# A change to a kernel

A Trainium2 kernel in raw Bass. Each change is traced through the code before it is run; then its result is given, and at the end why.

## The inputs

From the reference program:

~~~python
D_MODEL = 1024
BATCH = 1
SEQ = 256
DEPTH = 2
CHUNK = 64
D_PLE = 256
N_EVEN = (DEPTH + 1) // 2
N_ODD = DEPTH // 2
D_FF = 2816
A_HEADS = 8
A_KV_HEADS = 2
A_GROUP = A_HEADS // A_KV_HEADS
A_HEAD_DIM = 64
A_WIDTH = A_HEADS * A_HEAD_DIM
A_KV_WIDTH = A_KV_HEADS * A_HEAD_DIM
A_WINDOW = 128
A_PREV_CHUNKS = A_WINDOW // CHUNK
B_WIDTH = 512
B_BLOCKS = 8
B_BLOCK = B_WIDTH // B_BLOCKS
B_CONV = 4
RG_C = 8.0
AB_PROJ = A_WIDTH + 2 * A_KV_WIDTH + 2 * B_WIDTH
C_HEADS = 8
C_HEAD_DIM = 128
C_WIDTH = C_HEADS * C_HEAD_DIM
C_CONV = 4
C_PROJ = 4 * C_WIDTH + 2 * C_HEADS
DN_ALPHA = (2.0 * DEPTH) ** 0.25
DN_BETA = (8.0 * DEPTH) ** -0.25
LN_EPS = 1e-5
NORM_EPS = 1e-6
NEG = -1e30
GRID_W = 64
CTX_LEN = 256
HEAD_DIM = 64
A_GROUP_2 = A_HEADS // A_KV_HEADS
B_HEADS = 8
NA_ROWS = 8
NA_COLS = 16
Q_BLOCK = 128
ROPE_THETA = 10000.0
MLA_HEADS = 16
MLA_Q_LORA = 768
MLA_KV_LORA = 256
MLA_NOPE_DIM = 64
MLA_ROPE_DIM = 32
MLA_V_DIM = 64
CONV_WIDTH = 3
N_MOD = 6
EPS = 1e-6
def setup_inputs(seed=0):
    out = dict(first_inputs(seed))
    for name, value in second_inputs(seed + 1).items():
        if name != "x":
            out[name + "_2"] = value
    return out
def setup_inputs(seed=0):
    import zlib
    import numpy as np
    out = dict(_drawn_inputs(seed))
    spreads = {}
    factors = {'ple_bg': 8.0,
     'a_sinks': 8.0,
     'b_conv_b': 5.25,
     'b_ba': 8.0,
     'b_bx': 8.0,
     'c_norm_g': 8.0,
     'ctx_2': 5.83,
     'l0_q_gain_2': 8.0,
     'l0_k_gain_2': 8.0,
     'l0_rpb_2': 27.446,
     'l0_ln1_b_2': 2.795,
     'l0_conv_b_2': 8.0,
     'l0_ln2_b_2': 2.795,
     'l1_cq_gain_2': 8.0,
     'l1_ckv_gain_2': 8.0,
     'l1_w_uq_2': 5.629,
     'l1_ln1_b_2': 2.929,
     'l1_conv_b_2': 36.611,
     'l1_ln2_b_2': 2.867}
    for name, (base, spread) in spreads.items():
        noise = np.random.default_rng([zlib.crc32(name.encode()), seed]).standard_normal(out[name].shape)
        drawn = base * np.exp(spread * noise) if base else spread * noise
        out[name] = jnp.asarray(drawn.astype(out[name].dtype))
    for name, factor in factors.items():
        out[name] = (out[name] * factor).astype(out[name].dtype)
    return out
~~~

## The kernel

This version passes the check below. Parts that the changes do not touch are left out, as marked.

~~~python
from contextlib import ExitStack
import numpy as np
import concourse.bass as bass
from concourse import mybir
F32 = mybir.dt.float32
F32R = mybir.dt.float32r
ACT = mybir.ActivationFunctionType
ALU = mybir.AluOpType
AX = mybir.AxisListType
P = 128
D = 1024
KC = D // P
T = 256
# ... lines 14 to 63 left out
SECTIONS = ([("ffn1_0", 33), ("ab_in", 7), ("alibi", 2), ("ab_out", 4), ("ffn2_0", 33), ("ple_p_0", 1), ("ple_g_0", 4), ("ffn1_1", 33),
             ("c_k", 1), ("c_g", 1), ("c_k", 3), ("c_v", 4), ("c_q", 4), ("c_z", 4), ("c_out", 4), ("ffn2_1", 33), ("ple_p_1", 1),
# ... lines 66 to 73 left out
SPLIT = {"ab_in": [0, 1, 2, 3, 4, 5], "ab_out": [0, 1, 2, 3], "ple_g_0": [0, 1, 2, 3], "ple_g_1": [0, 1, 2, 3],
         **{name: [0, 1, 2, 3] for name in ("c_k", "c_v", "c_q", "c_z", "c_out")}}
# ... lines 76 to 82 left out
TILE0 = {}
# ... lines 84 to 86 left out
def _plan():
    raw = ffn = proj = 0
    for name, count in SECTIONS:
        n0 = len(LOADS)
        if name == "l0_ffn":
            FIRST["l0"], TILE0["l0"] = n0, len(TILES)
            t0, load = len(TILES), n0
            for k in range(NPAIR):
                slots, down = [load, load + 1], load + 2
                LOADS.extend(ROW[name] + r for r in (2 * k, 2 * k + 1, 2 * NPAIR + k, 3 * NPAIR + k))
                FREED.extend(("wl", t0 + 5 * k + 3 + j) for j in range(2))
# ... lines 98 to 107 left out
            for j in range(2):
                for k in range(NPAIR):
                    if k % 2 == 0:
                        LOADS.append(ROW[name] + 4 * NPAIR + k // 2)
                        FREED.append(("wl", t0 + (5 + j) * NPAIR + min(k + 1, NPAIR - 1) + 1))
# ... lines 113 to 120 left out
        if count == 3 * NPAIR:
            key, at = FFNS[ffn], []
            FIRST[key], TILE0[key] = n0, len(TILES)
            for j in range(count):
                at.append(len(LOADS))
                LOADS.append(ROW[name] + j)
                FREED.append(("wl", TILE0[key] + 6 * (j // 3) + (2, 5, 6)[j % 3]))
# ... lines 128 to 138 left out
        if j0 == 0:
            FIRST[name] = n0
            TILE0[name], RAW0[name] = len(TILES), raw
        for j in range(j0, j0 + count):
            AT[name, j] = n0 + j - j0
            LOADS.append(ROW[name] + j)
            if j in SPLIT.get(name, ()):
# ... lines 146 to 149 left out
                FREED.append(("wl", len(TILES)))
            elif name in ("alibi", "rpb"):
# ... lines 152 to 155 left out
    first, last, both = TILE0["c_k"], TILE0["c_out"] + 8, TILE0["l0"]
    turn = {"ffn1_1": 0, "ffn2_1": 4, "l1": 0}
    gate = TILE0["ple_g_1"]
    for i in range(len(TILES)):
        name = max((k for k in reversed(TILE0) if TILE0[k] <= i), key=TILE0.get)
        if name == "ple_g_1":
            BUF.append((4, 5, 2, 3, 4, 5, 0, 1)[i - gate])
        elif first <= i < last:
            BUF.append((i - first) % 4)
        elif both <= i < both + 7 * NPAIR:
            BUF.append((i - both) % 4)
        else:
            BUF.append((i - TILE0[name] + turn[name]) % NB if name in turn else i % NB)
        PREV.append(max((j for j in range(i) if BUF[j] == BUF[i]), default=None))
NB = 6
_plan()
LNS = ["ffn1_0", "ab", "ffn2_0", "ffn1_1", "c", "ffn2_1", "l0_1x", "l0_1c", "l0_2x", "l0_2c", "l1_1", "l1_2"]
Z0 = {"ffn1_0": 0, "ab": 8, "ffn2_0": 16, "ffn1_1": 24, "c": 32, "ffn2_1": 40, "l0_1x": 48, "l0_1c": 56, "l0_2": 64,
      "l1_1": 80, "l1_2": 88}
# ... lines 175 to 180 stand in the diff
CENTRED = LNS[6:10]
LN_GB = {name: (f"ln_g{k // 3}{k % 3}", f"ln_b{k // 3}{k % 3}") for k, name in enumerate(LNS[0:6])}
LN_COLS = ["l0_1", "l0_2", "l1_1"]
X_MADE = ["ffn1_0", "ffn1_1"]
# ... lines 185 to 190 left out
XSPLITS = ["ffn1_0", "ab", "ab2", "ffn2_0", "ple0", "ffn1_1", "c", "c2", "ffn2_1", "ple1", "l0_x", "l0_c", "l1"]
# ... lines 192 to 200 left out
    def at(self, name):
        return self.sem, self.names.index(name) + 1
    def end(self):
        return self.sem, len(self.names)
def build_program(nc, wstream, params, consts, xin, cin, pin, wab, crow, out):
    with ExitStack() as top:
# ... lines 207 to 209 left out
        def put(name, shape, dtype=F32, over=None):
            size = 4 * int(np.prod(shape))
            if over is None:
                at = place[0]
                place[0] += -(-size // 32) * 32
                assert place[0] <= nc.sbuf_usable_end, (name, place[0], nc.sbuf_usable_end)
            else:
                base, off = over
                at, room = spots[base]
                assert off + size <= room, (name, off, size, room)
                at += off
            spots[name] = (at, size)
            return nc.alloc_sbuf_tensor_at(name, [P] + list(shape), dtype, offset=at)
        spots = {}
        ring = put("ring", [RING, SLOT])
        XH = put("XH", [8192])
        X, H = put("X", [2, KC, T], over=("XH", 0)), put("H", [2, KC, T], over=("XH", 16384))
        xc = put("xc", [2, KC, 2, T], F32R, ("XH", 0))
        xc_whole = put("xc_whole", [2, KC, 2, T], over=("XH", 0))
        Z = put("Z", [2, KC, T])
        big = put("big", [17408])
        wh = put("wh", [NB, KC, P], F32R, ("big", 0))
        wl = put("wl", [NB, KC, P], F32R, ("big", 24576))
        xs = put("xs", [KC, 2, T], F32R, ("big", 49152))
# ... lines 234 to 253 left out
        ada_out = put("ada_out", [D], over=("free", 0))
        ps = top.enter_context(nc.psum_tensor("ps", [P, 8, 512], F32))
        def const(name):
            return CN[:, CCOL[name]:CCOL[name] + dict(CONSTS)[name]]
# ... lines 258 to 264 stand in the diff
        in_params, in_x0, in_consts, in_p, in_ctx, in_wab, out_done = (
            sem(n) for n in ("in_params", "in_x_first", "in_consts", "in_p", "in_ctx", "in_wab", "out_done"))
        in_x = [in_x0] + [sem(f"in_x_pair{q}") for q in (1, 2, 3)]
        slot_loaded = [sem(f"slot_loaded{i}") for i in range(RING)]
# ... lines 269 to 272 left out
        x_high, x_low = sem("x_high_done"), sem("x_low_done")
# ... lines 274 to 295 left out
        signal = {"wl": low_part, "pj": proj_done, "gu": gate_up_done, "dn": down_done, "ada": ada_done,
# ... lines 297 to 314 left out
        def parts_of(i):
            hi, lo = (fwh, fwl) if TILE0["l0"] <= i < TILE0["l1"] else (wh, wl)
            return hi[:, BUF[i], :, :], lo[:, BUF[i], :, :]
        def act_high(i):
            act.wait_ge(*loaded(TILES[i][0]))
            if PREV[i] is not None:
                name, value = TAKEN[PREV[i]]
                act.wait_ge(signal[name], value)
            act.activation(parts_of(i)[0], tile_of(i), ACT.Copy).then_inc(high_part, 1)
        def dve_low(i):
            hi, lo = parts_of(i)
            dve.wait_ge(high_part, i + 1)
            dve.tensor_tensor(lo, tile_of(i), hi.bitcast(F32), ALU.subtract).then_inc(low_part, 1)
        def act_high_half(i, h):
# ... lines 329 to 333 left out
            act.activation(parts_of(i)[0][:, c, :], tile_of(i)[:, c, :], ACT.Copy).then_inc(high_part if h else first_high, 1)
        def dve_low_half(i, h):
# ... lines 336 to 338 left out
            dve.tensor_tensor(lo[:, c, :], tile_of(i)[:, c, :], hi[:, c, :].bitcast(F32),
                              ALU.subtract).then_inc(low_part if h else first_low, 1)
        def act_xhigh(src):
            for c in range(0, KC, 2):
                act.activation(xs[:, c:c + 2, 0, :], src[:, c:c + 2, :], ACT.Copy).then_inc(x_high, 1)
        def dve_xlow(name, src):
            k = 4 * XSPLITS.index(name)
            for q in range(4):
                c = slice(2 * q, 2 * q + 2)
                dve.wait_ge(x_high, k + q + 1)
                dve.tensor_tensor(xs[:, c, 1, :], src[:, c, :], xs[:, c, 0, :].bitcast(F32),
# ... lines 350 to 375 stand in the diff
            return 4 * XSPLITS.index(name)
        def tile_done(i):
            name, value = TAKEN[i]
# ... lines 379 to 381 left out
        def act_cond_silu(j, load):
            act.wait_ge(in_cond[j], 16 * load)
            act.activation(cond[j][:, :], cond[j][:, :], ACT.Silu).then_inc(cond_ready[j], 1)
# ... lines 385 to 422 left out
        def ln_half(name):
            return LN_HALF.get(name, 0)
        def ln_banks(name):
            return LN_BANKS.get(name, (4, 5))
# ... lines 427 to 433 left out
        def x_target(name, part, c):
            if name in ("l0_1x", "l0_1c"):
                return xc[:, ln_half(name), c, part, :]
            return xs[:, c, part, :]
# ... lines 438 to 445 left out
        def pe_mean(name):
            for q in range(4):
                pe.wait_ge(*paired(name, q))
                mm = pe.matmul(row(ln_banks(name)[0]), mean, ln_scratch(name)[0][:, q, :], start=(q == 0), stop=(q == 3))
            mm.then_inc(mean_done, 1)
        def pe_variance(name):
            for q in range(4):
                pe.wait_ge(squares_paired, 4 * CENTRED.index(name) + q + 1)
                mm = pe.matmul(row(ln_banks(name)[1]), mean, ln_scratch(name)[1][:, 2 * q, :], start=(q == 0),
                               stop=(q == 3))
            mm.then_inc(var_done, 1)
        def pe_moments(name):
            i, (sums, sq) = LNS.index(name), ln_scratch(name)
            for q in range(4):
                pe.wait_ge(*paired(name, q))
                mm = pe.matmul(row(4), mean, sums[:, q, :], start=(q == 0), stop=(q == 3))
                if q < 2:
                    pe.wait_ge(squared, 4 * i + q + 1)
                    for c in (2 * q, 2 * q + 1):
                        pe.matmul(row(5), mean, sq[:, c, :], start=(c == 0), stop=False)
            mm.then_inc(mean_done, 1)
            for q in (2, 3):
                pe.wait_ge(two_squares, 2 * MOMENTS.index(name) + q - 1)
                mm = pe.matmul(row(5), mean, sq[:, 2 * q, :], start=False, stop=(q == 3))
            mm.then_inc(var_done, 1)
        def pe_busy(n, b):
            for _ in range(n):
                pe.matmul(row(b), ident, CN[:, CCOL["cosA"]:CCOL["cosA"] + T], start=True, stop=True, skip_group_check=True)
# ... lines 474 to 494 left out
        def dve_centre(name, q):
# ... lines 496 to 498 left out
            dve.tensor_tensor(z, z, spread(row(ln_banks(name)[0])), ALU.subtract).then_inc(centred, 1)
# ... lines 500 to 511 left out
        def dve_less_mean(name, q):
            dve.wait_ge(squared, 4 * LNS.index(name) + q + 1)
            z = z_pair(name, q)
            dve.tensor_tensor(z, z, spread(row(4)), ALU.subtract).then_inc(less_mean, 1)
# ... lines 516 to 523 left out
        def dve_low_of_gained(name, q):
            dve.wait_ge(x_high, x_parts(X_AFTER[name]) + q + 1)
# ... lines 526 to 529 left out
            low.then_inc(x_low, 1)
# ... lines 531 to 534 left out
        def dve_modulated_low(name, q):
# ... lines 536 to 541 left out
            dve.wait_ge(x_high, x_parts(X_AFTER[name]) + q + 1)
            dve.wait_ge(low_whole, 8 * k + 2 * q + 2)
            c = slice(2 * q, 2 * q + 2)
            dve.tensor_tensor(x_target(name, 1, c), x_whole(name, c), x_target(name, 0, c).bitcast(F32),
                              ALU.subtract).then_inc(x_low, 1)
# ... lines 547 to 566 left out
        def dve_moments(name):
# ... lines 568 to 573 left out
            dve.tensor_tensor(lnv[:, 0:T], row(5), rstd[:, 0:T], ALU.subtract).then_inc(var_ready, 1)
# ... lines 575 to 604 left out
        def act_factor(name):
            i, eps = LNS.index(name), int(LNS.index(name) >= 6)
            if name in CENTRED:
                act.wait_ge(var_done, i + 1)
                act.activation(lnv[:, 0:T], row(ln_banks(name)[1]), ACT.Ln, bias=ln_eps[:, eps:eps + 1]).then_inc(ln_done, 1)
# ... lines 610 to 614 left out
        def act_x_high(name, c):
# ... lines 616 to 622 left out
            if c % 2:
                h.then_inc(x_high, 1)
        def act_layer_norm(name):
            act.preload_act_table_set("natural_log_exp_and_others")
            act_moments(name)
            act_factor(name)
            for c in range(KC):
                act_x_high(name, c)
        def act_moments(name):
# ... lines 632 to 634 left out
            act.activation(rstd[:, 0:T], row(4), ACT.Square).then_inc(square_of_mean, 1)
        def x_normed(name):
            return x_done, 8 * (X_MADE.index(name) + 1)
        def act_scale(name, halves=slice(0, 1)):
            if name in X_AFTER.values():
                act.wait_ge(x_high, x_parts(name) + 4)
            act.activation(Z[:, halves, :, :], X[:, halves, :, :], ACT.Copy, scale=ALPHA).then_inc(z_scaled, 1)
        def act_residual_of_gained(name, c0, c1):
            act.wait_ge(*x_split(name))
            act.wait_ge(x_high, x_parts(name) + 4)
# ... lines 645 to 649 left out
        def act_residual(name, c0=0, c1=KC):
            n, j = LN_COLS.index(name[0:4]), ln_half(name)
            if name in X_AFTER:
                act.wait_ge(*x_split(X_AFTER[name]))
                act.wait_ge(x_high, x_parts(X_AFTER[name]) + 4)
# ... lines 655 to 672 left out
        def pe_ffn(f, name):
# ... lines 674 to 686 left out
            def gate_up_first():
# ... lines 688 to 691 left out
                for c in range(KC):
                    if f == 0 and c == 4:
                        pe.wait_ge(low_part, 2)
                    if c % 2 == 0:
                        pe.wait_ge(x_low, x_parts(name) + c // 2 + 1)
# ... lines 697 to 716 left out
        def act_ffn(f, name, src, conv=None, ahead=0, after=()):
# ... lines 718 to 720 left out
            else:
                for q in range(4):
                    c = slice(2 * q, 2 * q + 2)
                    act.wait_ge(in_x[q], 16)
                    act.activation(xs[:, c, 0, :], src[:, c, :], ACT.Copy).then_inc(x_high, 1)
# ... lines 726 to 732 left out
            def hidden(t):
                n, k, gate = NT * f + t, t % 4, ps[:, 4 + t % 4, 0:T]
                act.wait_ge(gate_up_done, n + 1)
                if conv is None:
                    act.activation(sg[:, k, :], gate, ACT.Silu).then_inc(silu_done, 1)
                else:
# ... lines 739 to 742 left out
                    act.activation(sg[:, k, :], cg[:, k, :], ACT.Silu).then_inc(silu_done, 1)
                act.wait_ge(hidden_done, n + 1)
                act.activation(hh[:, t % 2, :], hT[:, k, :], ACT.Copy).then_inc(hidden_high, 1)
# ... lines 746 to 775 left out
        def dve_ffn(f, name, src, coef, conv=None, ahead=0, after=(), beside=None):
            i0 = TILE0[name]
            if f == 0:
                for q in range(4):
                    c = slice(2 * q, 2 * q + 2)
                    dve.wait_ge(x_high, q + 1)
                    dve.tensor_tensor(xs[:, c, 1, :], src[:, c, :], xs[:, c, 0, :].bitcast(F32), ALU.subtract).then_inc(x_low, 1)
# ... lines 783 to 785 left out
            def hidden(t):
# ... lines 787 to 799 left out
                dve.tensor_tensor(hl[:, t % 2, :], hT[:, k, :], hh[:, t % 2, :].bitcast(F32),
                                  ALU.subtract).then_inc(hidden_low, 1)
# ... lines 802 to 828 left out
        def pe_raw_tiles(section, first, n_tiles, kc, rhs, N, bank, per_slot=2, M=P):
# ... lines 830 to 938 left out
        def act_attention(*parts, beside=()):
            steps, base = att_steps(parts)
            n = len(steps)
            for i in range(n + 3):
                j = i - 2
                if 0 <= j < n:
                    if j >= 2:
                        act.wait_ge(valued, base + j - 1)
                    for h in range(2):
                        act.wait_ge(transposed, 2 * (base + j) + h + 1)
                        act.activation(steps[j][0]["pt"][j % 2][:, 512 * h:512 * h + 512], ps[:, 4 + h, :],
                                       ACT.Copy).then_inc(p_copied, 1)
# ... lines 951 to 1007 left out
        def pe_mixer_ab():
            t0 = TILE0["ab_in"]
            def bank(u):
# ... lines 1011 to 1033 left out
            for n in range(KC):
                i, c = TILE0["ab_out"] + n, (n + 4) % KC
                pe.wait_ge(x_low, 4 * XSPLITS.index("ab2") + n // 2 + 1)
# ... lines 1037 to 1047 left out
        def act_mixer_ab():
# ... lines 1049 to 1053 left out
            for t in range(12):
# ... lines 1055 to 1061 left out
                if t >= 8:
                    act.wait_ge(*tile_done(t0 + t))
                    act.activation(ab_q[:, t - 8, :], row(t % 4), ACT.Copy, scale=0.125).then_inc(ab_out_a, 1)
# ... lines 1065 to 1079 left out
            act.activation(ab_k[:, :], row(0), ACT.Copy).then_inc(ab_out_a, 1)
# ... lines 1081 to 1083 left out
            for tt in range(2):
                act.wait_ge(*raw_tile("ab_in", 1 + tt))
                act.activation(ab_v[:, tt, :], ps[:, 1 + tt, 0:P], ACT.Copy).then_inc(ab_out_a, 1)
            def y_high(q):
                c = slice(2 * q, 2 * q + 2)
                act.activation(xs[:, c, 0, :], ab_y[:, c, :], ACT.Copy).then_inc(x_high, 1)
# ... lines 1090 to 1105 left out
        def dve_mixer_ab():
# ... lines 1107 to 1127 left out
            for t in range(12):
# ... lines 1129 to 1134 left out
                if t < 8:
                    dve.wait_ge(*tile_done(t0 + t))
                    dst = ab_bx[:, t, 3:T + 3] if t < 4 else ab_bg[:, t - 4, :]
                    dve.tensor_copy(dst, row(t % 4)).then_inc(ab_out_v, 1)
# ... lines 1139 to 1170 left out
            def y_low(n, q):
                c = slice(2 * q, 2 * q + 2)
                dve.wait_ge(x_high, k + n + 1)
                dve.tensor_tensor(xs[:, c, 1, :], ab_y[:, c, :], xs[:, c, 0, :].bitcast(F32),
                                  ALU.subtract).then_inc(x_low, 1)
# ... lines 1176 to 1195 left out
        def dve_add_branch(section, name, t, coef, half=0):
            if t == 0:
                dve.wait_ge(z_scaled, ZIN[{"l0_1x": "even", "l0_1c": "even", "l1_1": "odd"}.get(name, name)])
            if section in SPLIT:
                dve.wait_ge(*tile_done(TILE0[section] + t))
# ... lines 1201 to 1203 left out
            dve.scalar_tensor_tensor(z, row(t % 4), coef, z, ALU.mult, ALU.add).then_inc(z_done, 1)
# ... lines 1205 to 1219 left out
        def act_ple_proj(i, part):
            for k in (2 * part, 2 * part + 1):
                act.wait_ge(*raw_tile(f"ple_p_{i}", 2 * k + 1))
                act.activation(flat(ple_pp, k), ps[:, (6, 7, 0, 1)[k], :], ACT.Copy, scale=0.5).then_inc(ple_proj, 1)
# ... lines 1224 to 1230 left out
        def act_ple(i):
            t0 = TILE0[f"ple_g_{i}"]
            def x_high_of_pair(q):
                c = slice(2 * q, 2 * q + 2)
                act.wait_ge(x_ple, 2 * q + 2)
                act.activation(xs2[:, c, 0, :], X[:, 0, c, :], ACT.Copy).then_inc(x_high, 1)
# ... lines 1237 to 1261 left out
        def dve_ple(i):
            t0 = TILE0[f"ple_g_{i}"]
            def x_low_of_pair(q):
                c = slice(2 * q, 2 * q + 2)
                dve.wait_ge(x_high, x_parts("ffn1_1") + q + 1)
                dve.tensor_tensor(xs2[:, c, 1, :], X[:, 0, c, :], xs2[:, c, 0, :].bitcast(F32),
                                  ALU.subtract).then_inc(x_low, 1)
# ... lines 1269 to 1275 left out
            for t in range(8):
# ... lines 1277 to 1284 left out
                if i == 1:
# ... lines 1286 to 1290 left out
                    for q in {5: (0,), 6: (1, 2), 7: (3,)}.get(t, ()):
# ... lines 1292 to 1310 left out
        def act_even_high(q):
# ... lines 1312 to 1314 left out
            act.activation(e_xh[:, :, c, :], H[:, :, c, :], ACT.Copy).then_inc(e_x_high, 1)
        def dve_even_low(q):
            c = slice(2 * q, 2 * q + 2)
            dve.wait_ge(e_x_high, q + 1)
            dve.tensor_tensor(e_xl[:, :, c, :], H[:, :, c, :], e_xh[:, :, c, :].bitcast(F32),
                              ALU.subtract).then_inc(e_x_low, 1)
# ... lines 1321 to 1324 left out
        P0, PT0, c_z = (put(n, s, over=("big", o)) for n, s, o in
                        (("c_P0", [2, 8, CH], 16384), ("c_PT0", [2, 8, CH], 20480), ("c_z", [8, T], 16384)))
# ... lines 1327 to 1329 left out
        S = [None, put("c_S1", [8, P], over=("big", 40960)), put("c_S2", [8, P], over=("big", 45056)),
             put("c_S3", [8, P], over=("hsc", 0))]
        o_sq = put("c_osq", [4, 8, CH], over=("hsc", 4096))
        V, nWT, c_ksq, c_o = put("c_V", [8, 2, P], over=("H", 8192)), KB, H[:, 0], c_k
# ... lines 1334 to 1350 left out
        c_gate_v = Steps(sem("c_gate_vector"), ["eps", "b", "a", "neg", "sp", "g", "E", "eDm0", "eDm1", "gl", "b2", "left",
                                                "eD0", "eD1"])
        c_gate_a = Steps(sem("c_gate_scalar"), ["alog", "exp", "ln", "beta", "cols", "eD0", "eD1"]
                         + [f"eg{n}" for n in range(4)] + ["log", "b2", "inv"])
        c_tap, c_conv, c_silu, c_squared = (sem("c_" + n) for n in ("tap_done", "conv_done", "silu_done", "k_squared"))
        c_z_a = sem("c_z_done")
# ... lines 1357 to 1373 left out
        c_o_p = Steps(sem("c_out_tensor"), [f"o{c}" for c in range(4)] + [f"var{c}" for c in range(4)])
        c_o_a = Steps(sem("c_out_scalar"), [f"sq{c}" for c in range(4)] + [x for c in range(4) for x in (f"ln{c}", f"rn{c}")])
        c_o_v = Steps(sem("c_out_vector"), [f"r{c}" for c in range(4)] + [f"z{n}" for n in range(4)])
# ... lines 1377 to 1387 stand in the diff
                        mm = pe.matmul(ps[r, b, h * CH:h * CH + n], lhs(h, r), rhs(h, r), start=True, stop=True,
                                       skip_group_check=True)
                return mm
            def product(b, g, lhs, rhs):
                return blocks(b, lambda h, r: lhs[r, g, h, :], lambda h, r: rhs[r, g, h, :])
            def inverse(name, lhs, rhs, waits=(), bank=0):
                for g in G2:
                    for steps, step in waits:
                        pe.wait_ge(*steps.at((step, g)))
                    product(4 + 2 * g + bank, g, lhs, rhs).then_inc(*c_inv_p((name, g)))
            def flipped(name, src, waits, bank):
                for g in G2:
                    for steps, step in waits:
                        pe.wait_ge(*steps.at((step, g)))
                    blocks(4 + 2 * g + bank, lambda h, r: src[r, g, h, :],
# ... lines 1403 to 1461 left out
            def mean_of_squares(c, b):
                pe.wait_ge(c_qsq, 4)
                pe.wait_ge(*c_o_a.at(f"sq{c}"))
                pe.matmul(ps[:, b, :], ones, c_q[:, :, cs(c)], start=True, stop=False)
                pe.matmul(ps[:, b, :], ones, o_sq[:, c, :, :], start=False, stop=True).then_inc(*c_o_p(f"var{c}"))
            pe_two_tiles(t0, 0, 1, x_parts("c"))
# ... lines 1468 to 1512 left out
            inverse("PT1", P0, PT0, bank=1)
# ... lines 1514 to 1568 left out
            state_product(2)
            pe.wait_ge(c_att_v, 1)
            chunk_products(2, 1, c_q).then_inc(c_att_p, 1)
            outputs(0, 4)
# ... lines 1573 to 1595 stand in the diff
                act.wait_ge(*tile_done(t0 + t))
                act.activation(c_tile(t), row(t % 2), ACT.Copy, scale=pcol("c_cw", 72 + c_channel(t))).then_inc(c_tap, 1)
            def silu(t):
                act.wait_ge(c_conv, t + 1)
                act.activation(c_tile(t), c_tile(t), ACT.Silu).then_inc(c_silu, 1)
# ... lines 1601 to 1603 left out
            def copied(name, dst, bank):
                for g in G2:
                    act.wait_ge(*c_inv_p.at((name, g)))
                    act.activation(dst[:, g, :, :], heads_of(4 + 2 * g + bank), ACT.Copy).then_inc(*c_inv_a((name, g)))
            def square_o(c, b):
                act.wait_ge(*c_o_p.at(f"o{c}"))
                act.activation(o_sq[:, c, :, :], heads_of(b), ACT.Square, scale=P ** -0.5).then_inc(*c_o_a(f"sq{c}"))
            def norm_o(c, b):
                act.wait_ge(*c_o_p.at(f"var{c}"))
                rn = o_sq[:, c, :, :]
                act.activation(rn, heads_of(b), ACT.Ln, bias=c_eps[:, 1:2]).then_inc(*c_o_a(f"ln{c}"))
                act.wait_ge(*c_o_a.at(f"ln{c}"))
                act.activation(rn, rn, ACT.Exp, scale=-0.5).then_inc(*c_o_a(f"rn{c}"))
# ... lines 1617 to 1624 left out
            act.activation(g_e, g_e, ACT.Ln, bias=ones[:, 0:1]).then_inc(*c_gate_a("ln"))
# ... lines 1626 to 1669 left out
            act.preload_act_table_set("natural_log_exp_and_others")
# ... lines 1671 to 1673 left out
            act.activation(k_inv, k_log, ACT.Exp, scale=-1.0).then_inc(*c_gate_a("b2"))
            act.wait_ge(*c_gate_v.at("b2"))
# ... lines 1676 to 1730 left out
            for k, r in enumerate(RS):
                w = act.activation(nWT[:, :, 0, r], heads_of(4 + 2 * k), ACT.Copy)
            w.then_inc(*c_uw_a(("W", 0)))
            act_high(t0 + 27)
# ... lines 1735 to 1741 stand in the diff
                act.activation(S[1][:, QS[q], :], quad_of(5 + 2 * q), ACT.Copy).then_inc(c_s1, 1)
            act_high(t0 + 28)
            z_tile(1)
            act.wait_ge(*c_uw_p.at(("U", 1)))
            for q in G2:
                u = act.activation(V[:, QS[q], 1, :], quad_of(4 + 2 * q), ACT.Copy)
            u.then_inc(*c_uw_a(("U", 1)))
            act_high(t0 + 29)
            z_tile(2)
            act_high(t0 + 30)
            z_tile(3)
            act_high(t0 + 31)
            z_tile(4)
            act.wait_ge(c_att_p, 2)
            act.wait_ge(c_qg, 4)
            for k in range(4):
                act.activation(flat(c_q, k), flat(c_q, k), ACT.Square, scale=(P * 1e-6) ** 0.5).then_inc(c_qsq, 1)
            square_o(0, 4)
            act_high(t0 + 32)
# ... lines 1761 to 1780 stand in the diff
                act_high(i)
        def dve_mixer_c():
            t0 = TILE0["c_k"]
            def convolve(t):
                x, y = row(t % 2), c_tile(t)
# ... lines 1786 to 1793 left out
            def added(name, bank, alu=ALU.add, step=None):
                for g in G2:
                    dve.wait_ge(*c_inv_p.at((name, g)))
                    dve.tensor_tensor(Y[:, g, :, :], Y[:, g, :, :], heads_of(4 + 2 * g + bank),
# ... lines 1798 to 1811 left out
            def new_values(c):
                r, g = RS[c % 2], c // 2
                for q in G2:
                    dve.wait_ge(*c_scan_p.at(("WS", c, q)))
                    if c == 2:
                        dve.wait_ge(*c_uw_a.at(("U", 1)))
                    dve.tensor_tensor(V[r, QS[q], g, :], V[r, QS[q], g, :],
                                      ps[r, 5 + 2 * q, :].rearrange("p (h n) -> p h n", n=P),
                                      ALU.subtract).then_inc(*c_scan_v(("v", c, q)))
# ... lines 1821 to 1841 left out
            def scaled_o(c, b):
                dve.wait_ge(*c_o_a.at(f"rn{c}"))
                dve.tensor_tensor(c_o[:, :, cs(c)], heads_of(b), o_sq[:, c, :, :], ALU.mult).then_inc(*c_o_v(f"r{c}"))
            def gated_o(k):
                pair = flat(c_o, k)
                dve.scalar_tensor_tensor(pair, pair, pcol("c_ng"), flat(c_z, k), ALU.mult,
                                         ALU.mult).then_inc(*c_o_v(f"z{k}"))
# ... lines 1849 to 1855 stand in the diff
            dve_low(t0 + 2)
            convolve(0)
            dve_low(t0 + 3)
            gates = ps[:, 4, 0:32].rearrange("p (a k) -> p a k", a=2)
# ... lines 1860 to 1866 left out
            dve.wait_ge(*c_gate_a.at("ln"))
# ... lines 1868 to 1898 left out
            dve.wait_ge(*c_gate_a.at("b2"))
            dve.tensor_tensor(k_b2, g_beta, k_inv, ALU.mult).then_inc(*c_gate_v("b2"))
            dve.wait_ge(*c_gate_v.at("b2"))
# ... lines 1902 to 1953 left out
            added("X1", 0, ALU.subtract, "Ya")
# ... lines 1955 to 1963 left out
            added("X2", 1, ALU.subtract, "Yb")
# ... lines 1965 to 1978 left out
            new_values(1)
# ... lines 1980 to 1986 left out
            decayed_q(3)
            new_values(2)
            decayed_state(3)
# ... lines 1990 to 2014 stand in the diff
                    dve_pair("c", t // 2)
                if t + 4 < 8:
                    dve_low(TILE0["c_out"] + t + 4)
                elif t + 2 < 8:
# ... lines 2019 to 2045 left out
        def act_slot_high(s):
# ... lines 2047 to 2051 left out
            elif s >= 2 and s != 6:
                before, k = E_SLOTS[4 if s == 8 else s - 2]
                act.wait_ge(raw_done, FREED[FIRST[before] + k][1])
            act.activation(slot_high(s), slot(n), ACT.Copy).then_inc(e_high, 1)
        def dve_slot_low(s):
            n = FIRST[E_SLOTS[s][0]] + E_SLOTS[s][1]
            dve.wait_ge(e_high, s + 1)
            dve.tensor_tensor(ring_low[:, n % RING, :], slot(n), slot_high(s).bitcast(F32),
                              ALU.subtract).then_inc(e_low, 1)
# ... lines 2061 to 2189 left out
        def act_even_mixer():
# ... lines 2191 to 2208 left out
            act.activation(e_vt[:, :], ps[:, 7, :], ACT.Copy).then_inc(*e_out("vt"))
# ... lines 2210 to 2212 left out
            for t in range(4):
                act.wait_ge(raw_done, R_IN + 7 + t)
                act.activation(e_qB[:, t, :], ps[:, t, :], ACT.Copy, scale=0.125).then_inc(*e_out(f"qB{t}"))
# ... lines 2216 to 2218 left out
            act.activation(e_vA[:, :, :], four(6), ACT.Copy).then_inc(*e_out("vA"))
            for t in range(4):
                act.wait_ge(raw_done, R_IN + 11 + t)
                act.activation(e_kB[:, t, :], ps[:, t, :], ACT.Copy).then_inc(*e_out(f"kB{t}"))
# ... lines 2223 to 2225 left out
            for tt in range(4):
                act.wait_ge(raw_done, R_IN + 15 + tt)
                act.activation(e_vB[:, tt, :], ps[:, tt, :], ACT.Copy).then_inc(*e_out(f"vB{tt}"))
            def y_high(j, q):
# ... lines 2230 to 2235 left out
                act.activation(e_yh[:, j, c, :], e_y[:, j, c, :], ACT.Copy).then_inc(e_y_high, 1)
# ... lines 2237 to 2243 left out
        def dve_even_mixer():
# ... lines 2245 to 2274 left out
            def y_low(j, q):
                c = slice(2 * q, 2 * q + 2)
                dve.wait_ge(e_y_high, 4 * j + q + 1)
                dve.tensor_tensor(e_yl[:, j, c, :], e_y[:, j, c, :], e_yh[:, j, c, :].bitcast(F32),
                                  ALU.subtract).then_inc(e_y_low, 1)
# ... lines 2280 to 2296 left out
        def pe_both_ffn():
# ... lines 2298 to 2341 left out
            for c in range(KC):
                if c % 2 == 0:
                    pe.wait_ge(x_low, x_parts("l0_c") + c // 2 + 1)
# ... lines 2345 to 2364 left out
        def act_both_ffn():
# ... lines 2366 to 2384 left out
            def hidden(t, ahead=()):
# ... lines 2386 to 2392 left out
                act.activation(fsg[:, k, :, :], fcg[:, k, :, :], ACT.Silu).then_inc(silu_done, 1)
                buf, at = hidden_of(t)
                act.wait_ge(hidden_done, n + 1)
                act.activation(fh[:, k, :, :], buf[:, at, :, :], ACT.Copy).then_inc(hidden_high, 1)
            def last_high(m):
# ... lines 2398 to 2404 left out
                act.activation(next(last_parts(m)), buf[:, at:at + 2, j, :], ACT.Copy).then_inc(f_high, 1)
# ... lines 2406 to 2451 left out
        def dve_both_ffn():
# ... lines 2453 to 2483 left out
            def hidden(t, ahead=()):
# ... lines 2485 to 2498 left out
                dve.tensor_tensor(fl[:, k, :, :], buf[:, at, :, :], fh[:, k, :, :].bitcast(F32),
                                  ALU.subtract).then_inc(hidden_low, 1)
            def last_low(m):
# ... lines 2502 to 2505 left out
                dve.tensor_tensor(lo, buf[:, at:at + 2, j, :], hi.bitcast(F32), ALU.subtract).then_inc(f_low, 1)
# ... lines 2507 to 2617 left out
        def act_m_high(s):
# ... lines 2619 to 2630 left out
            act.activation(m_wh[M_PLACE[s]][:, 0:n], slot(m_load(s))[:, 0:n], ACT.Copy).then_inc(m_w_high, 1)
# ... lines 2632 to 2639 left out
        def act_y_high(q):
# ... lines 2641 to 2643 left out
            act.activation(m_yh[:, c, :], m_y[:, c, :], ACT.Copy).then_inc(m_y_high, 1)
        def dve_y_low(q):
            dve.wait_ge(m_y_high, q + 1)
            c = slice(2 * q, 2 * q + 2)
            dve.tensor_tensor(m_yl[:, c, :], m_y[:, c, :], m_yh[:, c, :].bitcast(F32), ALU.subtract).then_inc(m_y_low, 1)
# ... lines 2649 to 2655 left out
            def tile(s, at, b, kc, hi, lo, N, width, ready=None):
                w_hi, w_lo = m_parts(s, kc, width)
                pe.wait_ge(m_w_low, s + 1)
                for c in range(kc):
                    if ready is not None and c % 2 == 0:
                        pe.wait_ge(ready, c // 2 + 1)
                    pe.matmul(ps[:, b, 0:N], w_hi[:, c, at:at + P], hi[:, c, :], start=(c == 0), stop=False)
                    pe.matmul(ps[:, b, 0:N], w_lo[:, c, at:at + P], hi[:, c, :], start=False, stop=False)
                    mm = pe.matmul(ps[:, b, 0:N], w_hi[:, c, at:at + P], lo[:, c, :], start=False, stop=(c == kc - 1))
                mm.then_inc(raw_done, 1)
# ... lines 2666 to 2732 left out
        def act_odd_mixer():
            R_IN = RAW0["l1_in"]
            def rsqrt(i, N):
                act.wait_ge(*m_v_.at(f"eps{i}"))
                act.activation(m_rq[:, i, 0:N], m_rq[:, i, 0:N], ACT.Ln).then_inc(*m_a(f"ln{i}"))
                act.wait_ge(*m_a.at(f"ln{i}"))
                act.activation(m_rq[:, i, 0:N], m_rq[:, i, 0:N], ACT.Exp, scale=-0.5).then_inc(*m_a(f"rs{i}"))
            for t in range(6):
                act.wait_ge(raw_done, R_IN + t + 1)
                act.activation(m_cq_sq[:, t, :], row(t % 4), ACT.Square)
                act.activation(m_cq[:, t, :], row(t % 4), ACT.Copy).then_inc(*m_a(f"cq{t}"))
# ... lines 2744 to 2752 left out
            for q in range(3):
                act.activation(m_cqh[:, 2 * q:2 * q + 2, :], m_cq[:, 2 * q:2 * q + 2, :], ACT.Copy).then_inc(*m_a(f"cqh{q}"))
            for t in range(2):
                act.wait_ge(raw_done, R_IN + 7 + t)
                act.activation(m_ckv_sq[:, t, :], ps[:, 2 + t, :], ACT.Square)
                act.activation(m_ckv[:, t, :], ps[:, 2 + t, :], ACT.Copy).then_inc(*m_a(f"ckv{t}"))
            act.wait_ge(raw_done, R_IN + 9)
            act.activation(m_kr[0:ROPE, :], ps[0:ROPE, 0, :], ACT.Copy).then_inc(*m_a("kr"))
# ... lines 2761 to 2763 left out
            for c in range(2):
                act.activation(m_ckvh[:, c, :], m_ckv[:, c, :], ACT.Copy).then_inc(*m_a(f"ckvh{c}"))
# ... lines 2766 to 2772 left out
            for t in range(4):
                act.wait_ge(*raw_tile("l1_uq", 8 + t))
                act.activation(m_qr[:, t, :], row(t % 4), ACT.Copy, scale=m_scale).then_inc(*m_a(f"qr{t}"))
            for t in range(8):
                act.wait_ge(*raw_tile("l1_ukv", t))
                act.activation(m_k[0:NOPE, 2 * t, :], ps[0:64, t % 4, :], ACT.Copy).then_inc(*m_a(f"kn{t}"))
            for s_ in range(2):
                for tt in range(4):
                    act.wait_ge(*raw_tile("l1_ukv", 8 + 4 * s_ + tt))
                    act.activation(m_v[:, tt, s_ * 512:(s_ + 1) * 512], ps[:, tt, :],
                                   ACT.Copy).then_inc(*m_a(f"v{s_}{tt}"))
# ... lines 2784 to 2789 left out
        def dve_odd_mixer():
# ... lines 2791 to 2795 left out
            for i, (name, dst, N, n, gain) in enumerate((("cq", m_cq, T, 6, "cq_gain"),
# ... lines 2797 to 2805 left out
                if name == "cq":
                    dve_m_low(0)
                    for q in range(3):
                        dve.wait_ge(*m_a.at(f"cqh{q}"))
                        c = slice(2 * q, 2 * q + 2)
                        low = dve.tensor_tensor(m_cql[:, c, :], m_cq[:, c, :], m_cqh[:, c, :].bitcast(F32), ALU.subtract)
                    low.then_inc(*m_v_("cql"))
                    dve_m_low(1)
                else:
                    dve_m_low(2)
                    for c in range(2):
                        dve.wait_ge(*m_a.at(f"ckvh{c}"))
                        low = dve.tensor_tensor(m_ckvl[:, c, :], m_ckv[:, c, :], m_ckvh[:, c, :].bitcast(F32), ALU.subtract)
# ... lines 2819 to 2866 left out
        def tiles(section):
            return TILE0[section], TILE0[section] + 1
# ... lines 2869 to 2887 left out
        def act_program():
            act_ffn(0, "ffn1_0", X[:, 0], after=tiles("ab_in"))
            act.wait_ge(eps_set, 3)
            act_layer_norm("ffn1_0")
            act_mixer_ab()
            act_layer_norm("ab")
            act_ffn(1, "ffn2_0", None, ahead=2, after=tiles("ple_g_0"))
            act_layer_norm("ffn2_0")
            act_ple(0)
# ... lines 2897 to 2904 stand in the diff
            act_even_mixer()
            act_both_ffn()
            act_odd_mixer()
            act.wait_ge(valued, ATT0["m"] + 16)
            for i in tiles("l1"):
                act_high(i)
            act_layer_norm("l1_1")
            act_ffn(5, "l1", None, conv=1, ahead=2)
            act.preload_act_table_set("natural_log_exp_and_others")
# ... lines 2914 to 3031 left out
    def put(name, a):
        n = dict(CONSTS)[name]
        c[:, CCOL[name]:CCOL[name] + n] = a[:, 0:n]
# ... lines 3035 to 3072 left out
        at = (1, 0, 1)[u]
# ... lines 3074 to 3081 left out
    for name, at in (("c_q", 0), ("c_k", D), ("c_v", 2 * D), ("c_z", 3 * D)):
# ... lines 3083 to 3097 left out
    def put(name, a):
        a = np.asarray(a).reshape(-1, P).T
        pv[:, PCOL[name]:PCOL[name] + a.shape[1]] = a
# ... lines 3101 to 3127 left out
    for which, name in enumerate(("b_wa", "b_wx")):
# ... lines 3129 to 3145 left out
~~~

## The check

Each version is built for the chip and then run in the instruction-level simulator with its race detector on. The run must end, and the outputs must be finite and agree with the reference within bounds. A version can fail by a data race, a semaphore race, a deadlock, NaN or inf, wrong values, a read of memory that it has not written, or a refusal by the build. The simulator fills memory that was never written with NaN and refuses most reads of bytes that still belong to an earlier tile. The race detector takes semaphore waits and drains, with what follows from them, as order. Queue order serves between TensorE's matmuls and transposes, except in the row-tile case below; on another engine it does not order a compute instruction's write after an earlier compute instruction's read, whatever the distance. It also counts as data races, when nothing orders them, two engines on one PSUM bank and 32-partition quadrant, reads included; two matmuls from different row tiles of one tiling mode into one bank and quadrant; and two Pool instructions in which different Q7 cores both read or both write the same 16 partitions, the cores being counted from each operand's start partition. A wait on an engine's compute instruction covers its earlier compute instructions. Most reads of SBUF or PSUM bytes last written under another tensor's name are refused, padding included.

## Change 1, to the kernel above

~~~diff
--- before.py
+++ after.py
@@ -175,6 +175,7 @@
 LN_HALF = {"l0_1c": 1, "l0_2c": 1}
 LN_BANKS = {"l0_1c": (0, 1), "l0_2x": (0, 1)}
 LN_LATE = LNS[6:]
+C_LATE = {30: 5, 31: 3}
 POOLED = ["ffn1_0", "ab", "ffn2_0", "ffn1_1", "ffn2_1", "l1_2"]
 PAIR0 = {name: sum(1 if k in POOLED else 4 for k in LNS[0:i]) for i, name in enumerate(LNS)}
 MOMENTS = LNS[0:6] + LNS[10:12]
@@ -258,7 +259,7 @@
         def pcol(name, i=0, n=1):
             return PV[:, PCOL[name] + i:PCOL[name] + i + n]
         ident, mean, ones = const("ident"), const("mean"), const("ones")
-        xs2 = put("xs2", [KC, 2, T], F32R, ("XH", 16384))
+        xs2, xo = (put(n, [KC, 2, T], F32R, ("XH", at)) for n, at in (("xs2", 16384), ("xo", 0)))
         flat = lambda buf, k: buf[:, 2 * k:2 * k + 2, :].rearrange("p a n -> p (a n)")
         row = lambda b: ps[:, b, 0:T]
         four = lambda b: ps[:, b, :].rearrange("p (u n) -> p u n", u=4)
@@ -350,26 +351,26 @@
                                   ALU.subtract).then_inc(x_low, 1)
         def x_split(name):
             return x_low, 4 * (XSPLITS.index(name) + 1)
-        def pe_tile(i, b, parts=None):
+        def pe_tile(i, b, parts=None, x=xs):
             w = BUF[i]
             pe.wait_ge(low_part, i + 1)
             for c in range(KC):
                 if parts is not None and c % 2 == 0:
                     pe.wait_ge(x_low, parts + c // 2 + 1)
-                pe.matmul(row(b), wh[:, w, c, :], xs[:, c, 0, :], start=(c == 0), stop=False)
-                pe.matmul(row(b), wl[:, w, c, :], xs[:, c, 0, :], start=False, stop=False)
-                mm = pe.matmul(row(b), wh[:, w, c, :], xs[:, c, 1, :], start=False, stop=(c == KC - 1))
+                pe.matmul(row(b), wh[:, w, c, :], x[:, c, 0, :], start=(c == 0), stop=False)
+                pe.matmul(row(b), wl[:, w, c, :], x[:, c, 0, :], start=False, stop=False)
+                mm = pe.matmul(row(b), wh[:, w, c, :], x[:, c, 1, :], start=False, stop=(c == KC - 1))
             mm.then_inc(proj_done, 1)
-        def pe_two_tiles(i, b, b2, parts):
+        def pe_two_tiles(i, b, b2, parts, x=xs):
             pe.wait_ge(low_part, i + 2)
             for c in range(KC):
                 if c % 2 == 0:
                     pe.wait_ge(x_low, parts + c // 2 + 1)
                 for k, bank in enumerate((b, b2)):
                     w = BUF[i + k]
-                    pe.matmul(row(bank), wh[:, w, c, :], xs[:, c, 0, :], start=(c == 0), stop=False)
-                    pe.matmul(row(bank), wl[:, w, c, :], xs[:, c, 0, :], start=False, stop=False)
-                    mm = pe.matmul(row(bank), wh[:, w, c, :], xs[:, c, 1, :], start=False, stop=(c == KC - 1))
+                    pe.matmul(row(bank), wh[:, w, c, :], x[:, c, 0, :], start=(c == 0), stop=False)
+                    pe.matmul(row(bank), wl[:, w, c, :], x[:, c, 0, :], start=False, stop=False)
+                    mm = pe.matmul(row(bank), wh[:, w, c, :], x[:, c, 1, :], start=False, stop=(c == KC - 1))
                     if c == KC - 1:
                         mm.then_inc(proj_done, 1)
         def x_parts(name):
@@ -1377,11 +1378,13 @@
         def pe_mixer_c():
             t0 = TILE0["c_k"]
             def tile(t):
-                if t >= 26:
+                if t >= 30:
+                    pe.wait_ge(*c_o_a.at(f"ln{t - 30}"))
+                elif t >= 26:
                     pe.wait_ge(c_z_a, t - 25)
                 elif t >= 2:
                     pe.wait_ge(c_conv, t - 1)
-                pe_tile(t0 + t, t % 2)
+                pe_tile(t0 + t, C_LATE.get(t, t % 2))
             def blocks(b, lhs, rhs, n=CH):
                 for h in range(8):
                     for r in RS:
@@ -1573,23 +1576,24 @@
             tile(29)
             from_state(3)
             outputs(1, 6)
-            tile(30)
             pe.wait_ge(c_att_v, 2)
             outputs(2, 2)
-            tile(31)
             outputs(3, 7)
             mean_of_squares(0, 5)
             mean_of_squares(1, 3)
-            pe.wait_ge(c_z_a, 7)
+            pe.wait_ge(c_z_a, 5)
             mean_of_squares(2, 0)
+            pe.wait_ge(c_z_a, 6)
+            mean_of_squares(3, 1)
+            tile(30)
+            tile(31)
+            pe.wait_ge(*c_o_a.at("ln3"))
+            pe_two_tiles(TILE0["c_out"], 0, 1, x_parts("c2"), xo)
             pe.wait_ge(c_z_a, 8)
-            mean_of_squares(3, 1)
-            pe.wait_ge(*c_o_a.at("ln1"))
-            k = 4 * XSPLITS.index("c2")
-            for t in range(8):
+            for t in range(2, 8):
                 if t >= 4:
                     pe.wait_ge(z_done, Z0["c"] + t - 3)
-                pe_tile(TILE0["c_out"] + t, t % 4, k if t == 0 else None)
+                pe_tile(TILE0["c_out"] + t, t % 4, x=xo)
         def act_mixer_c():
             t0 = TILE0["c_k"]
             def tap(t):
@@ -1735,7 +1739,7 @@
             silu(23)
             def z_tile(t):
                 act.wait_ge(*tile_done(t0 + 24 + t))
-                act.activation(c_z[:, t, :], row(t % 2), ACT.Silu).then_inc(c_z_a, 1)
+                act.activation(c_z[:, t, :], row(C_LATE.get(24 + t, t % 2)), ACT.Silu).then_inc(c_z_a, 1)
             z_tile(0)
             for q in G2:
                 act.wait_ge(*c_scan_p.at(("Kv", 0, q)))
@@ -1761,20 +1765,24 @@
             z_tile(5)
             square_o(1, 6)
             act_high(t0 + 33)
-            z_tile(6)
-            act_high(t0 + 34)
+            act.preload_act_table_set("natural_log_exp_and_others")
             square_o(2, 2)
-            z_tile(7)
-            act.preload_act_table_set("natural_log_exp_and_others")
-            act_high(t0 + 35)
             square_o(3, 7)
             norm_o(0, 5)
             norm_o(1, 3)
             norm_o(2, 0)
             norm_o(3, 1)
-            for k in range(4):
+            def o_high(k):
                 act.wait_ge(*c_o_v.at(f"z{k}"))
-                act.activation(xs[:, 2 * k:2 * k + 2, 0, :], c_o[:, 2 * k:2 * k + 2, :], ACT.Copy).then_inc(x_high, 1)
+                act.activation(xo[:, 2 * k:2 * k + 2, 0, :], c_o[:, 2 * k:2 * k + 2, :], ACT.Copy).then_inc(x_high, 1)
+            z_tile(6)
+            o_high(0)
+            o_high(1)
+            z_tile(7)
+            o_high(2)
+            o_high(3)
+            act_high(t0 + 34)
+            act_high(t0 + 35)
             for t in range(4, 8):
                 act_high(TILE0["c_out"] + t)
             for i in tiles("ffn2_1"):
@@ -1849,7 +1857,7 @@
             def o_low(k):
                 dve.wait_ge(x_high, 4 * XSPLITS.index("c2") + k + 1)
                 c = slice(2 * k, 2 * k + 2)
-                dve.tensor_tensor(xs[:, c, 1, :], c_o[:, c, :], xs[:, c, 0, :].bitcast(F32), ALU.subtract).then_inc(x_low, 1)
+                dve.tensor_tensor(xo[:, c, 1, :], c_o[:, c, :], xo[:, c, 0, :].bitcast(F32), ALU.subtract).then_inc(x_low, 1)
             dve.memset(c_eps[:, 0:1], 1e-6)
             dve.memset(c_eps[:, 1:2], P * 1e-12).then_inc(*c_gate_v("eps"))
             dve_x("ffn1_1")
@@ -1990,25 +1998,26 @@
             dve_low(t0 + 31)
             state(3)
             attention(1)
+            new_values(3)
             dve_low(t0 + 32)
-            new_values(3)
             dve_low(t0 + 33)
-            dve_low(t0 + 34)
-            dve_low(t0 + 35)
             scaled_o(0, 4)
             scaled_o(1, 6)
             scaled_o(2, 2)
             scaled_o(3, 7)
             dve.wait_ge(*c_o_v.at("r3"))
-            dve.wait_ge(c_z_a, 8)
+            dve.wait_ge(c_z_a, 6)
             gated_o(0)
             gated_o(1)
             o_low(0)
             gated_o(2)
             o_low(1)
+            dve.wait_ge(c_z_a, 8)
             gated_o(3)
             o_low(2)
             o_low(3)
+            dve_low(t0 + 34)
+            dve_low(t0 + 35)
             for t in range(8):
                 dve_add_branch("c_out", "c", t, 1.0)
                 if t % 2:
@@ -2897,8 +2906,8 @@
             act_ffn(2, "ffn1_1", X[:, 0], ahead=4, after=tiles("c_k"))
             act_layer_norm("ffn1_1")
             act_mixer_c()
+            act_layer_norm("c")
             act.dma_start(X[:, 1, :, :], cin).then_inc(in_ctx, 16)
-            act_layer_norm("c")
             act_ffn(3, "ffn2_1", None, ahead=2, after=tiles("ple_g_1"))
             act_layer_norm("ffn2_1")
             act_ple(1)
~~~

### Trace

1. The diff, hunk by hunk.
 - `C_LATE = {30: 5, 31: 3}`: PSUM banks for mixer-c tiles 30 and 31.
 - `xo`, F32R `[KC, 2, T]`, placed over XH at byte 0.
 - `pe_tile` and `pe_two_tiles` take an operand `x`.
 - `tile(t)`: for t>=30 it waits `ln{t-30}` in place of `c_z_a`, and uses bank 5 or 3.
 - PE tail: tiles 30 and 31 move behind the four `mean_of_squares`, the `c_z_a` waits become 5 and 6, and c_out tiles 0 and 1 run paired from `xo`.
 - `z_tile` reads the `C_LATE` bank.
 - ACT tail: z_tile 6 and 7 and `act_high` 34 and 35 move behind the norms, and `o_high` writes `xo`.
 - `o_low` uses `xo`.
 - DVE tail: `new_values(3)` moves earlier, lows 34 and 35 move later, and the `c_z_a` wait splits into 6 and 8.
 - The `cin` DMA moves behind `act_layer_norm("c")`.

2. Space of `xo`. It takes 8*2*256*4 = 16384 bytes at XH 0, exactly under `X`; `xs2` and `H` start at 16384. No SBUF is added. Who still needs X? `Z` carries the residual: `act_scale` copies ALPHA*X into Z, and `dve_add_branch` for t=0 waits `z_scaled`. The ACT lines from `z_tile(0)` to the end of `act_mixer_c` contain no `act_scale`, and an `act_scale` after that point would block c_out tile 0 for ever in the passing kernel, so Z is scaled before any `o_high`. Whether another mixer-c buffer or the LN scratch lies over XH 0 to 16383 is decided in omitted lines.

3. Is the ACT write to `xo` ordered after ACT's own read of X in the scaling? `o_high(0)` waits `z0` on DVE; DVE's `scaled_o(3, 7)` waits `rn3`, an ACT step long after the scaling. That wait covers the older ACT read. DVE's own older accesses to X are covered too: `rn3` follows `var3`, then PE's wait for `sq3`, then `o3`, whose PE stream waited `c_att_v` 2 from DVE.

4. Who writes `xo` before PE reads it? `o_high(k)` writes chunks 2k and 2k+1, part 0, and increments `x_high`; `o_low(k)` waits c2+k+1, writes part 1 and increments `x_low`. `pe_two_tiles(..., x_parts("c2"), xo)` waits parts+1 at c=0, +2 at c=2, up to +4 at c=6. Tiles 2 to 7 follow on PE. All 16 pieces are written under the name `xo`, as rounded F32R, with the same operand form as `xs`.

5. Tiles 30 and 31 still read `xs`. Formerly the output split overwrote `xs` after these tiles; now it goes to `xo`, so `xs` stays intact. The next write to `xs` comes with LN "c", which depends on c_out and so on later PE work.

6. Bank 5. `mean_of_squares(0, 5)` writes it and `norm_o(0, 5)` reads it in the Ln that increments `ln0`. `tile(30)` waits `ln0`, then writes row(5). Then `z_tile(6)` waits `tile_done(t0+30)` and reads bank 5. Bank 3 goes the same way with `ln1`, tile 31 and `z_tile(7)`. Do the step counts agree? The list is sq0 to sq3, then ln0, rn0, ln1, and so on; ACT issues all squares before `norm_o(0)`, so value 5 means ln0.

7. Banks 0 and 1. Tile 28 (bank 0) is read by `z_tile(4)`, which brings `c_z_a` to 5; PE waits 5 before `mean_of_squares(2, 0)`. Tile 29 (bank 1) is read by `z_tile(5)`, value 6, and PE waits 6. The paired tiles then need ln2 and ln3; `at("ln3")` covers both Ln reads. Both banks close.

8. Banks 2 to 5 afterwards. c_out tile 2 overwrites bank 2, read by `square_o(2, 2)` and by DVE `scaled_o(2, 2)`. The paired tiles waited the fourth `x_low` part, which DVE increments after `scaled_o`; closed. Tile 3 overwrites bank 3, read by `z_tile(7)`; `pe.wait_ge(c_z_a, 8)` stands before the loop. Tile 4 (bank 0) waits Z0+1, tile 7 (bank 3) waits Z0+4. LN "c" later writes banks 4 and 5: the same wait covers `z_tile(6)`, and the x_low wait covers `scaled_o(0, 4)`.

9. Waits lost with the old tile 30 and 31 places. These tiles supplied `c_z_a` 5 and 6 and low_part t0+31 and t0+32 before `outputs(2, 2)`, `outputs(3, 7)` and the means. Does bank 2, 7, 5 or 3 now have an unordered reader? `c_att_v` 2 covers DVE through `attention(1)`. `new_values(3)` reads banks 5 and 7 and makes the V that chunk 3's output consumes; the wait for it is in omitted lines that did not change. ACT's bank 5 and 7 reads for S[1] precede z_tile(1), and tile(29) waits `c_z_a` 4. `mean_of_squares` 0 and 1 wait sq0 and sq1, covering older ACT reads. No gap shows.

10. Counters. `low_part` and `high_part` are cumulative: ACT issues 33, 34, 35, 36 and up; DVE issues 31, 32, 33, 34, 35, then 36. Order is kept. `proj_done` is incremented for 30, 31, 32, 33, 34 and up; at c=7 the pair increments k=0 and then k=1. `c_o_v` goes r0 to r3, then z0 to z3, as listed.

11. Weight buffers: tile 30 uses buffer 2, 31 uses 3, 32 uses 0, 33 uses 1, 34 uses 2, 35 uses 3. `act_high(t0+34)` waits tile 30 through `PREV`; closed. The pair needs low_part t0+34, that is lows 32 and 33, both ahead of `scaled_o`.

12. Cycle test. ACT: norms, z6 (PE tile 30, ln0), o_high 0 and 1 (z0, z1), z7 (tile 31), o_high 2 and 3, high 34 and 35. DVE: r3, `c_z_a` 6 (met by z_tile(5)), z0, z1, o_low 0 (o_high 0), z2, o_low 1, `c_z_a` 8 (z7), z3, o_low 2 and 3, low 34 and 35. o_high 2 needs z2, issued before the wait for 8. PE reaches tiles 30 and 31 on ln0 and ln1, and the pair on ln3. Each edge points backwards. `new_values(3)` needs only PE scan work that precedes any use of tile 32.

13. `gated_o(2)` reads c_z tiles 4 and 5, value 6; `gated_o(3)` reads 6 and 7, value 8. ffn2_1 tiles go to buffers 4 and 5, at big bytes 16384 to 24575, which is `c_z`. Does ACT overwrite it too soon? `o_high(3)` waits z3, the last read of `c_z`, before these highs.

14. Silu in z_tile(6) and (7) follows a preload of the log/exp set. The Trainium skill's activation pages say a back-end pass places a load before each activation that needs one, and that Copy and cheap functions are in every set. This costs time; `act_layer_norm("c")` preloads again before its Ln.

15. The `cin` DMA writes X[:, 1], the bytes of xo chunks 4 to 7. Behind LN "c", ACT has waited `var_done`, which PE increments after all c_out matmuls. At the old place those reads could still be running; the move orders them. `in_ctx` keeps its count of 16.

16. Forecast: no fault shows. The riskiest access is `xo` over X. Its writes are closed by the `z{k}` waits and its reuse by the DMA's new place behind LN "c"; the bank 5 and 3 reuse is closed by `ln0`, `ln1` and `c_z_a` 8. What remains is an unseen alias in XH.

Verdict before the run: it passes the check (chance of passing: 80 in 100).

### Result

The version passed the check. It also gave the right result on a Trainium2 chip.

## Why change 1 passed

A near version failed with a data race:

~~~text
RaceCondition: Single-core race (core 0)
WRITE(X_51) without proper synchronization with prior op READ(xo_87) which is PE instruction #7297, but this WRITE is only synchronized with PE instructions through #7283. The current op is SDMA packets on HWDGE queue of Activation (qActDynamicHW) engines 0,1,2,3,4,5,6,7,8,9,10,11,12,13,14,15 (#7 on engine 0).
Prior Instruction I-8040 :  PE Matmult out=[dt.float32@ps_set:[[4096, 128], [1, 256]]] in=[dt.float32r@xo_87_set+2048:[[4096, 128], [1, 256]], dt.float32r@wl_58_set+512:[[6144, 128], [1, 128]]] start_tensor_calc=False stop_tensor_calc=False tile_size=(128, 128) tile_position=(0, 0) 
[cut]
~~~

From that version to this one:

~~~diff
--- before.py
+++ after.py
@@ -2907,6 +2907,6 @@
             act_layer_norm("ffn1_1")
             act_mixer_c()
+            act_layer_norm("c")
             act.dma_start(X[:, 1, :, :], cin).then_inc(in_ctx, 16)
-            act_layer_norm("c")
             act_ffn(3, "ffn2_1", None, ahead=2, after=tiles("ple_g_1"))
             act_layer_norm("ffn2_1")
~~~

`xo` lies at XH byte 0, on top of `X`, 16384 bytes. `X[:, 1, :, :]` is its second half, elements 2048 to 4095, which are chunks 4 to 7. The c_out matmuls now read `xo` where they used to read `xs`, so the Activation-queue load `act.dma_start(X[:, 1, :, :], cin)` overwrites bytes that PE may still need.

The near version differs only in issuing that DMA before `act_layer_norm("c")`. Its message names the DMA's write to X against a PE read at `xo_87_set+2048`, which is chunk 4, part 0. The second operand, `wl_58_set+512`, is buffer 0, chunk 4. ACT's last weight splits had covered PE only through #7283. The read #7297 is 14 later, which fits the `wl` matmul of chunk 4 in c_out tile 4, likely the first uncovered tile.

In this version the DMA follows the layer norm. ACT there reads `row(4)`, which `pe_moments` writes after every c_out tile, so PE's `xo` reads come first. The ACT wait on that moment result is in left-out lines; the passing run bears it out.

The deciding rule comes from the message and the check: a write needs a wait that covers another engine's earlier read of the same bytes. The old kernel could load early because c_out then read `xs`, not XH.

The trace in hindsight. Step 15 decided it: it named chunks 4 to 7 of `xo`, said reads "could still be running" at the old place, and the near run shows exactly that.

One ground in step 15 is not printed: "ACT has waited `var_done`" appears only in the branch for `CENTRED` names, and "c" is not among `LNS[6:10]`. What ACT waits on for "c" is in left-out lines.

Step 9 also rested on an omitted wait, the one for chunk 3's values, and step 2 on unseen aliases in XH. The passing run found no fault in either, and the chip's right result agrees.

To carry over. When an operand is moved onto bytes that another tensor's DMA refills, check that the refill is issued behind a wait that covers the last matmul reading the operand, not only the earlier tiles.
